# A change to a kernel

A Trainium2 kernel in Tile. Each change is traced through the code before it is run; then its result is given, and at the end why.

## The inputs

From the reference program:

~~~python
D_MODEL = 1024
BATCH = 1
SEQ = 1024
DEPTH = 2
DEC_BATCH = 8
DEC_SEQ = 1
PAST_LEN = 4096
PAGE_SIZE = 128
HEAD_DIM = 64
MIX_WIDTH = 384
N_GROUPS = MIX_WIDTH // HEAD_DIM
N_BRANCH = 4
CONV_WIDTH = 3
SWA_WINDOW = 128
SWA_Q_HEADS = 6
SWA_KV_HEADS = 2
SWA_REP = SWA_Q_HEADS // SWA_KV_HEADS
CHUNK = 128
DIL_GROUPS = ((128, 1), (512, 4), (2048, 16))
DIL_HEADS = N_GROUPS // len(DIL_GROUPS)
BLOCK = 128
ROPE_THETA = 10000.0
EPS = 1e-6
NEG_INF = -1e30
SPLIT_SIZES = (MIX_WIDTH, MIX_WIDTH, MIX_WIDTH, MIX_WIDTH,
               SWA_Q_HEADS * HEAD_DIM, SWA_KV_HEADS * HEAD_DIM, SWA_KV_HEADS * HEAD_DIM, MIX_WIDTH,
               MIX_WIDTH, MIX_WIDTH, MIX_WIDTH,
               MIX_WIDTH, MIX_WIDTH, MIX_WIDTH, MIX_WIDTH)
IN_COLS = sum(SPLIT_SIZES)
SPLIT_POINTS = tuple(int(s) for s in np.cumsum(SPLIT_SIZES)[:-1])
kernel_name = "hybrid_parallel_gated_mixers_step"
_drawn_inputs = setup_inputs
def setup_inputs(seed: int = 0) -> dict:
    key = jax.random.key(seed)
    ks = jax.random.split(key, 19)
    def nrm(k, shape, scale):
        return scale * jax.random.normal(k, shape, jnp.float32)
    n_swa = min(SWA_WINDOW, PAST_LEN)
    dil_rows = [min(w, PAST_LEN) for w, _ in DIL_GROUPS]
    return {
        "x_prompt": nrm(ks[0], (BATCH, SEQ, D_MODEL), 1.0),
        "x_sample": nrm(ks[1], (DEC_BATCH, DEC_SEQ, D_MODEL), 1.0),
        "state_conv": nrm(ks[2], (DEPTH, DEC_BATCH, CONV_WIDTH - 1, MIX_WIDTH), 0.5),
        "cache_swa_kv": nrm(ks[3], (DEPTH, DEC_BATCH, n_swa, 2, SWA_KV_HEADS, HEAD_DIM), 1.0),
        "cache_dil1_kv": nrm(ks[4], (DEPTH, DEC_BATCH, dil_rows[0], 2, DIL_HEADS, HEAD_DIM), 1.0),
        "cache_dil4_kv": nrm(ks[5], (DEPTH, DEC_BATCH, dil_rows[1], 2, DIL_HEADS, HEAD_DIM), 1.0),
        "cache_dil16_kv": nrm(ks[6], (DEPTH, DEC_BATCH, dil_rows[2], 2, DIL_HEADS, HEAD_DIM), 1.0),
        "norm_g": 1.0 + nrm(ks[7], (DEPTH, D_MODEL), 0.05),
        "w_in": nrm(ks[8], (DEPTH, D_MODEL, IN_COLS), D_MODEL ** -0.5),
        "conv_w": nrm(ks[9], (DEPTH, CONV_WIDTH, MIX_WIDTH), CONV_WIDTH ** -0.5),
        "attn_sinks": nrm(ks[10], (DEPTH, SWA_Q_HEADS), 1.0),
        "v_ln_g": 1.0 + nrm(ks[11], (DEPTH, MIX_WIDTH), 0.05),
        "v_ln_b": nrm(ks[12], (DEPTH, MIX_WIDTH), 0.02),
        "w_spatial": nrm(ks[13], (DEPTH, N_GROUPS, CHUNK, CHUNK), 0.5 * CHUNK ** -0.5),
        "b_spatial": 1.0 + nrm(ks[14], (DEPTH, N_GROUPS, CHUNK), 0.1),
        "w_branch": nrm(ks[15], (DEPTH, N_BRANCH, MIX_WIDTH, D_MODEL), MIX_WIDTH ** -0.5),
        "w_merge": nrm(ks[16], (DEPTH, D_MODEL, N_BRANCH * D_MODEL), D_MODEL ** -0.5),
        "w_out": nrm(ks[17], (DEPTH, D_MODEL, D_MODEL), D_MODEL ** -0.5),
        "final_norm_g": 1.0 + nrm(ks[18], (D_MODEL,), 0.05),
    }
def setup_inputs(seed=0):
    import zlib
    import numpy as np
    out = dict(_drawn_inputs(seed))
    spreads = {}
    factors = {'attn_sinks': 8.0, 'v_ln_b': 2.903}
    for name, (base, spread) in spreads.items():
        noise = np.random.default_rng([zlib.crc32(name.encode()), seed]).standard_normal(out[name].shape)
        drawn = base * np.exp(spread * noise) if base else spread * noise
        out[name] = __import__('jax').numpy.asarray(drawn.astype(out[name].dtype))
    for name, factor in factors.items():
        out[name] = (out[name] * factor).astype(out[name].dtype)
    return out
~~~

## The kernel

This version passes the check below. Parts that the changes do not touch are left out, as marked.

~~~python
from contextlib import ExitStack
import concourse.bass as bass
import concourse.tile as tile
from concourse import mybir
from concourse._compat import with_exitstack
F32 = mybir.dt.float32
F32R = mybir.dt.float32r
AF = mybir.ActivationFunctionType
ALU = mybir.AluOpType
AX = mybir.AxisListType
P = 128
DM = 1024
KT = 8
SEQ = 1024
NS = 8
T = SEQ + NS
CH = 344
NCH = 3
MIX = 384
IN_COLS = 5248
EPS = 1e-6
(A_B, A_C, A_H, A_G, S_Q, S_K, S_V, S_G, C_U, C_V, C_G, D_Q, D_K, D_V, D_G) = (
    0, 384, 768, 1152, 1536, 1920, 2048, 2176, 2560, 2944, 3328, 3712, 4096, 4480, 4864)
DIL = (1, 4, 16)
ROWS = (128, 512, 2048)
@with_exitstack
def kernel_body(ctx: ExitStack, tc: tile.TileContext, i, o, c):
    nc = tc.nc
# ... lines 29 to 35 stand in the diff
    psA = ctx.enter_context(tc.tile_pool(name="psA", bufs=4, space=bass.MemoryType.PSUM))
    psS = ctx.enter_context(tc.tile_pool(name="psS", bufs=2, space=bass.MemoryType.PSUM))
# ... lines 38 to 43 stand in the diff
        return psS.tile([P, 512], F32, tag="sc", name="sc")
    def pmisc():
        return psM.tile([P, 512], F32, tag="ms", name="ms")
    def ctmp(name):
# ... lines 48 to 53 stand in the diff
    sp.dma_start(band, c["band"])
    blk2 = cp.tile([P, P], F32, name="blk2")
    sp.dma_start(blk2, c["blk2"])
    onesm = cp.tile([P, P], F32, name="onesm")
# ... lines 58 to 62 left out
    epst = cp.tile([P, 1], F32, name="epst")
    pool.memset(epst, EPS)
    gcol = cp.tile([P, 2, KT], F32, name="gcol")
    sp.dma_start(gcol, i["norm_g"].rearrange("l (k p) -> p l k", p=P))
    def blkcols(n):
        return slice(NS + P * n, NS + P * (n + 1))
    pieces = []
# ... lines 70 to 73 left out
    for l in range(2):
        for nm, ov in (("cache_swa_kv", "swa_s"), ("cache_dil1_kv", "dil_s0")):
            for b0 in (0, 4):
                s_ = i[nm][l, b0:b0 + 4, 1:128].rearrange("b r t h d -> b (r t h d)")
                d_ = o[ov][l, b0:b0 + 4, 0:127].rearrange("b r t h d -> b (r t h d)")
                pieces.append((d_.rearrange("b (q n) -> b q n", q=4), s_.rearrange("b (q n) -> b q n", q=4)))
        for b in range(NS):
            s_ = flat(i["cache_dil4_kv"][l, b, 1:512])
            d_ = flat(o["dil_s1"][l, b, 0:511])
            flatcopy(d_, s_, 511 * 256)
            s_ = flat(i["cache_dil16_kv"][l, b, 1:2048])
            d_ = flat(o["dil_s2"][l, b, 0:2047])
            n = 2047 * 256 // 8
            for q in range(8):
                flatcopy(d_[q * n:(q + 1) * n], s_[q * n:(q + 1) * n], n)
        pieces.append((o["conv_s"][l, :, 0, :], i["state_conv"][l, :, 1, :]))
    pieces.reverse()
# ... lines 91 to 103 stand in the diff
        pool.tensor_tensor(lo, raw, hi.bitcast(F32), op=ALU.subtract)
        return hi, lo
    def win_cols(l, c0, n):
        return i["w_in"][l, :, c0:c0 + n].rearrange("(k p) m -> p k m", p=P)
    def w_std(src, kt):
        r = split_w([P, kt, P], [(lambda t: t, src)])
        copy_piece()
        return r
    def w_pair(l, c0, j):
        r = split_w([P, KT, P], [
            (lambda t: t[:, :, 0:64], win_cols(l, c0 + 64 * j, 64)),
            (lambda t: t[:, :, 64:128], win_cols(l, c0 + 192 + 64 * j, 64))])
        copy_piece()
        return r
    def mm_chunk(ps, w, kt, xh, xl, ch):
# ... lines 119 to 125 stand in the diff
        for ch in range(NCH):
            ps = pacc()
# ... lines 128 to 205 stand in the diff
                act.activation(q[:, cs], ps, AF.Copy)
            fm_tile(w, KT, hh, hl, ev)
            qs = slot(name + "s")
            for a in range(4):
                b = a ^ 1
                sp.dma_start(qs[a * 32:(a + 1) * 32, :], q[b * 32:(b + 1) * 32, :])
            dve.tensor_tensor(q, q, cosT, op=ALU.mult)
# ... lines 213 to 220 stand in the diff
            for k0 in range(0, KT, kk):
                dmas = []
                c0 = 0
                for col, n in srcs:
                    src = i["w_in"][l, k0 * P:(k0 + kk) * P, col:col + n].rearrange("(k p) m -> p k m", p=P)
                    dmas.append((lambda t, c0=c0, n=n: t[:, :, c0:c0 + n], src))
                    c0 += n
                ws.append(split_w([P, kk, N], dmas))
                copy_piece()
            for n in list(range(8)) + [8]:
                cols = blkcols(n) if n < 8 else slice(0, NS)
                M = P if n < 8 else NS
                ps = pacc()
# ... lines 234 to 240 stand in the diff
        vnat = [sl.tile([P, 2, 512], F32, tag="slot", name=f"vn{q}") for q in range(4)]
        vcs = slot("vcs")
        vsam, cvs = vcs[:NS, 0:512], vcs[:NS, 512:512 + MIX]
        def vdst(n):
# ... lines 245 to 253 stand in the diff
            sp.dma_start(vscr[n * P:(n + 1) * P, :], vdst(n))
        for nm, off in (("swa_p", 0), ("dil_p0", 128), ("dil_p1", 256), ("dil_p2", 384)):
            dst = o[nm][l, 0, :, 1].rearrange("t h d -> t (h d)")
            nb = dst.shape[0] // P
            for n in range(nb):
                sp.dma_start(dst[n * P:(n + 1) * P, :], vdst(8 - nb + n)[:, off:off + P])
            dst = o[nm.replace("_p", "_s")]
            dst = dst[l, :, dst.shape[2] - 1, 1].rearrange("b h d -> b (h d)")
            sp.dma_start(dst, vsam[:, off:off + P])
        def load_v(a):
# ... lines 264 to 292 stand in the diff
                lnr = sm.tile([P, 9], F32, tag="lnr", name="lnr")
                act.activation(lnr, lnmv[:, :, 1], AF.Sqrt, bias=epst)
                dve.reciprocal(lnr, lnr)
            v = cdst(n)
            dve.tensor_scalar(v, v, lnmv[:M, n, 0:1], lnr[:M, n:n + 1], op0=ALU.subtract, op1=ALU.mult)
# ... lines 298 to 305 stand in the diff
            for g in range(3):
                pe.transpose(ps[:, g * P:(g + 1) * P], wsp[:, g0 + g], ident)
            dve.tensor_copy(wsT[:, g0:g0 + 3], ps[:, :3 * P].rearrange("p (g t) -> p g t", g=3))
        pool.affine_select(wsT, wsT, pattern=[[0, 6], [1, P]], compare_op=ALU.is_ge, fill=0.0, base=0,
                           channel_multiplier=-1)
        yC = [slot(f"yC{j}") for j in range(3)]
        for j in range(3):
# ... lines 313 to 315 left out
            for n0 in (0, 4):
                ps = pmisc()
                for n in range(4):
                    for h in range(2):
                        g = 2 * j + h
                        pe.matmul(ps[h * 64:(h + 1) * 64, n * P:(n + 1) * P], cdst(n0 + n)[:, g * 64:(g + 1) * 64],
                                  wsT[:, g], start=True, stop=True)
# ... lines 323 to 328 stand in the diff
            kx = sl.tile([P, 8, P], F32, tag="slot", name="kx")
            for n0 in range(0, nb, 4):
                m = min(4, nb - n0)
                ps = pmisc()
# ... lines 333 to 339 left out
            kr = sm.tile([NS, P], F32, tag="kr", name="kr", bufs=2)
            dve.tensor_copy(kr, ps[:NS, :P])
            dst = o[nm.replace("_p", "_s")]
            dst = dst[l, :, dst.shape[2] - 1, 0].rearrange("b h d -> b (h d)")
# ... lines 344 to 353 left out
        def exps(s, nk, negm, den):
            for h in range(2):
                act.activation(s[:, h, :nk], s[:, h, :nk], AF.Exp, bias=negm[:, h:h + 1],
                               accum_out=den[:, h:h + 1])
# ... lines 358 to 366 left out
                for h in range(2):
                    pe.matmul(out[h * 64:(h + 1) * 64, :], vs[b][h], pt[:, (h * kb + b) * P:(h * kb + b + 1) * P],
                              start=(b == 0), stop=(b == kb - 1))
# ... lines 370 to 375 stand in the diff
        for n in range(8):
            nk = 256 if n else P
            mask = band if n else band[:, P:256]
            kcols = slice(NS + P * (n - 1), NS + P * (n + 1)) if n else blkcols(0)
# ... lines 380 to 398 left out
        def decode(kind, qs, ks, O):
            isB = kind == "B"
            sd = sm.tile([P, 3, 2, NS], F32, tag="sd", name="sd")
            sx = sl.tile([NS, 3, 2, P + 1], F32, tag="slot", name="sx")
            psn = pmisc()
            qscr = dscr(f"qscr{kind}{l}", [3, NS, P])
            kc = None
# ... lines 406 to 414 stand in the diff
                    kc = load_c(j, 0)
                ps = pmisc()
                pe.transpose(ps[:NS, :P], qs[j][:, 0:NS], ident)
# ... lines 418 to 424 stand in the diff
                                  qb.rearrange("p b (h d) -> p b h d", h=2), axis=AX.X, op=ALU.add)
                qk = sm.tile([P, NS], F32, tag="qk", name="qk")
                dve.tensor_tensor(qk, qs[j][:, 0:NS], ks[j][:, 0:NS], op=ALU.mult)
# ... lines 428 to 451 left out
            else:
                mm = sm.tile([NS, 2], F32, tag="dmm", name="dmm")
# ... lines 454 to 464 left out
            for j in range(3):
                for h in range(2):
                    pe.transpose(ps[:, (j * 2 + h) * NS:(j * 2 + h + 1) * NS], sx[:, j, h, 0:P], ident[:NS, :NS])
            pd = sm.tile([P, 3, 2, NS], F32, tag="pd", name="pd")
            dve.tensor_copy(pd.rearrange("p j h b -> p (j h b)"), ps[:, :48])
# ... lines 470 to 480 stand in the diff
                    else:
                        oj = po[hs, j * NS:(j + 1) * NS].unsqueeze(1)
                        pnj, pdj = pn[:, j:j + 1, h], pd[:, j:j + 1, h]
# ... lines 484 to 497 stand in the diff
            for nm, src, lst in (("dqs", dq, dqs), ("dks", dk, dks)):
                t = sm.tile([P, NS], F32, tag=f"{nm}{g}", name=f"{nm}{g}")
                dve.tensor_copy(t, src[:, 0:NS])
                lst.append(t)
# ... lines 502 to 540 left out
            elif g == 1:
                sv = sscr.rearrange("(b i r) c -> r i b c", b=2, i=P, r=4)
                for r in range(4):
# ... lines 544 to 549 stand in the diff
        mx = sm.tile([P, 8, 2], F32, tag="mx", name="mx", bufs=1)
        ew = sm.tile([P, 8, 3, 2], F32, tag="ew", name="ew", bufs=1)
        dw = sm.tile([P, 8, 3, 2], F32, tag="dwp", name="dwp", bufs=1)
# ... lines 553 to 561 left out
        ps = pmisc()
        pe.transpose(ps[:48, :P], ew.rearrange("p n g e -> p (n g e)"), ident)
        ewt = sm.tile([48, P], F32, tag="kr", name="ewt", bufs=2)
        dve.tensor_copy(ewt, ps[:48, :P])
        ascr = dscr(f"ascr{l}", [48, P])
# ... lines 567 to 626 stand in the diff
        def split_m(m, ch):
# ... lines 628 to 639 stand in the diff
                yh.append(th)
                yl.append(tl)
            for m in range(KT):
# ... lines 643 to 649 left out
                wg = w_std(i["w_merge"][l, :, n * DM + m * P:n * DM + (m + 1) * P].rearrange("(k p) m -> p k m", p=P), KT)
                if bi == 0:
# ... lines 652 to 657 stand in the diff
                    mm_chunk(pg, wg, KT, hh, hl, ch)
# ... lines 659 to 670 stand in the diff
            mh[m], ml[m] = slot(f"mh{m}", F32R), slot(f"ml{m}", F32R)
        for ch in range(NCH):
# ... lines 673 to 736 stand in the diff
_INS = ["x_prompt", "x_sample", "state_conv", "cache_swa_kv", "cache_dil1_kv", "cache_dil4_kv", "cache_dil16_kv",
        "norm_g", "w_in", "conv_w", "attn_sinks", "v_ln_g", "v_ln_b", "w_spatial", "b_spatial", "w_branch", "w_merge",
        "w_out", "final_norm_g"]
# ... lines 740 to 746 left out
def _constants():
# ... lines 748 to 752 left out
    cos, sin = np.cos(ang).astype(f), np.sin(ang).astype(f)
    q, k = np.arange(P)[:, None], np.arange(2 * P)[None, :]
    dist = q - k + P
    band = np.where((dist >= 0) & (dist <= P), f(0), f(-8e30)).astype(f)
    kk = np.arange(P)[None, :]
# ... lines 758 to 760 left out
def kernel(**inputs):
# ... lines 762 to 765 left out
    arrays, ins, outs, cons = {}, {}, {}, {}
    for name in _INS:
        a = np.ascontiguousarray(inputs[name])
        arrays[f"in_{name}_dram"] = a
        ins[name] = nc.dram_tensor(f"in_{name}_dram", a.shape, mybir.dt.from_np(a.dtype), kind="ExternalInput").ap()
    for name, a in _constants().items():
        arrays[f"const_{name}_dram"] = a
        cons[name] = nc.dram_tensor(f"const_{name}_dram", a.shape, F32, kind="ExternalInput").ap()
    for k, (name, shape) in enumerate(_OUTS):
        outs[name] = nc.dram_tensor(f"out_{k}_dram", shape, F32, kind="ExternalOutput").ap()
# ... lines 776 to 779 left out
~~~

## The check

Each version is built for the chip and then run in the instruction-level simulator with its race detector on. The run must end, and the outputs must be finite and agree with the reference within bounds. A version can fail by a data race, a semaphore race, a deadlock, NaN or inf, wrong values, a read of memory that it has not written, or a refusal by the build. The simulator fills memory that was never written with NaN and refuses most reads of bytes that still belong to an earlier tile. Tile gives a tile its slot at its first write; tiles of one tag take their slots in the order in which the code first writes them, while other ready work may be reordered; a deadlock over slots is found when the kernel is built.

## Change 1, to the kernel above

~~~diff
--- before.py
+++ after.py
@@ -29,7 +29,7 @@
     pe, act, dve, pool, sp = nc.tensor, nc.scalar, nc.vector, nc.gpsimd, nc.sync
     cp = ctx.enter_context(tc.tile_pool(name="cp", bufs=1))
     wp = ctx.enter_context(tc.tile_pool(name="wp", bufs=4))
-    sl = ctx.enter_context(tc.tile_pool(name="sl", bufs=35))
+    sl = ctx.enter_context(tc.tile_pool(name="sl", bufs=31))
     tp = ctx.enter_context(tc.tile_pool(name="tp", bufs=2))
     sm = ctx.enter_context(tc.tile_pool(name="sm", bufs=1))
     dr = ctx.enter_context(tc.tile_pool(name="dr", bufs=1, space=bass.MemoryType.DRAM))
@@ -38,6 +38,8 @@
     psM = ctx.enter_context(tc.tile_pool(name="psM", bufs=2, space=bass.MemoryType.PSUM))
     def slot(name, dt=F32):
         return sl.tile([P, T], dt, tag="slot", name=name)
+    def dec(shape, name):
+        return sl.tile(shape, F32, tag="dec", name=name, bufs=3)
     def pacc():
         return psA.tile([P, 512], F32, tag="acc", name="acc")
     def pscore():
@@ -48,6 +50,14 @@
         return tp.tile([P, CH], F32, tag="ct", name=name, bufs=4)
     def dscr(name, shape):
         return dr.tile(shape, F32, tag=name, name=name)
+    marks = []
+    nosync = mybir.DependencyInfo(mybir.DependencyClass.NoSync, mybir.DependencyReason.DATA)
+    def mark(ins):
+        marks.append(ins.ins)
+    def load(dst, src, dist):
+        d_ = sp.dma_start(dst, src)
+        if len(marks) >= dist:
+            tc.add_manual_dep(d_.ins, marks[-dist].name, nosync, reason="prefetch distance")
     ident = cp.tile([P, P], F32, name="ident")
     sp.dma_start(ident, c["ident"])
     band = cp.tile([P, 256], F32, name="band")
@@ -91,13 +101,12 @@
     nload = [0]
     def copy_piece():
         nload[0] += 1
-        if pieces and nload[0] > 6:
-            d_, s_ = pieces.pop()
-            sp.dma_start(d_, s_)
+        if pieces and nload[0] > 8:
+            load(*pieces.pop(), 2)
     def split_w(shape, dmas):
         raw = wp.tile(list(shape), F32, tag="wr", name="wr", bufs=2)
         for sel, src in dmas:
-            sp.dma_start(sel(raw), src)
+            load(sel(raw), src, 4)
         hi = wp.tile(list(shape), F32R, tag="wh", name="wh", bufs=4)
         act.activation(hi, raw, AF.Copy)
         lo = wp.tile(list(shape), F32R, tag="wl", name="wl", bufs=4)
@@ -119,7 +128,9 @@
         cs = slice(ch * CH, (ch + 1) * CH)
         hi, lo = w
         for k in range(kt):
-            pe.matmul(ps[:, :CH], hi[:, k], xh[k][:, cs], start=(k == 0), stop=False)
+            mm = pe.matmul(ps[:, :CH], hi[:, k], xh[k][:, cs], start=(k == 0), stop=False)
+            if k == 0 and kt == KT and ch == 0:
+                mark(mm)
             pe.matmul(ps[:, :CH], hi[:, k], xl[k][:, cs], start=False, stop=False)
             pe.matmul(ps[:, :CH], lo[:, k], xh[k][:, cs], start=False, stop=(k == kt - 1))
     def fm_tile(w, kt, xh, xl, consumer):
@@ -128,78 +139,83 @@
             mm_chunk(ps, w, kt, xh, xl, ch)
             consumer(ch, slice(ch * CH, (ch + 1) * CH), ps[:, :CH])
     xres = [dscr(f"xres{l}", [KT, P, T]) for l in range(2)]
-    xT = [slot(f"x0_{k}") for k in range(KT)]
-    xin = []
-    xs = slot("xs")[:NS, :DM]
-    sp.dma_start(xs, i["x_sample"].rearrange("b s d -> (b s) d"))
-    for n in range(8):
-        xb = slot(f"xin{n}")
-        sp.dma_start(xb[:, :DM], i["x_prompt"][0, n * P:(n + 1) * P, :])
-        xin.append(xb)
-    for k in range(KT):
-        ps = pmisc()
-        pe.transpose(ps[:, 0:NS], xs[:, k * P:(k + 1) * P], ident[:NS, :NS])
-        act.activation(xT[k][:, 0:NS], ps[:, 0:NS], AF.Copy)
-    for n0 in (0, 3, 6):
-        nb = min(3, 8 - n0)
-        for k in range(KT):
-            ps = pmisc()
-            for n in range(nb):
-                pe.transpose(ps[:, n * P:(n + 1) * P], xin[n0 + n][:, k * P:(k + 1) * P], ident)
-            dst = xT[k][:, NS + n0 * P:NS + (n0 + nb) * P]
-            if k % 2:
-                act.activation(dst, ps[:, :nb * P], AF.Copy)
-            else:
-                dve.tensor_copy(dst, ps[:, :nb * P])
-    def square_acc(acc, x, first):
+    def new_h(l):
+        return [[slot(f"h{l}{a}_{k}", F32R) for k in range(KT)] for a in "hl"]
+    def take_x(l, k, cs, x, h, ssq, eng):
+        act.activation(h[0][k][:, cs], x, AF.Identity, scale=gcol[:, l, k:k + 1])
+        dve.scalar_tensor_tensor(h[1][k][:, cs], x, gcol[:, l, k:k + 1], h[0][k].bitcast(F32)[:, cs],
+                                 op0=ALU.mult, op1=ALU.subtract)
+        square_acc(ssq[:, cs], x, k == 0, eng)
+    def square_acc(acc, x, first, eng):
         if first:
             act.activation(acc, x, AF.Square)
         else:
-            sq = ctmp("sq")
-            act.activation(sq, x, AF.Square)
-            dve.tensor_tensor(acc, acc, sq, op=ALU.add)
-    def norm_chunk(l, xt, ch, nh):
-        cs = slice(ch * CH, (ch + 1) * CH)
-        ps = pmisc()
-        pe.matmul(ps[:, :CH], onesm, ssq[:, cs], start=True, stop=True)
-        rs = rss[:, cs]
-        act.activation(rs, ps[:, :CH], AF.Sqrt, bias=epst, scale=1.0 / DM)
-        dve.reciprocal(rs, rs)
+            w = x.shape[1]
+            sq = tp.tile([P, 392], F32, tag="sq", name="sq", bufs=2)
+            act.activation(sq[:, :w], x, AF.Square)
+            eng.tensor_tensor(acc, acc, sq[:, :w], op=ALU.add)
+    xs = slot("xs")[:NS, :DM]
+    sp.dma_start(xs, i["x_sample"].rearrange("b s d -> (b s) d"))
+    xin = []
+    def load_x(n0, n1):
+        for n in range(n0, n1):
+            xb = slot(f"xin{n}")
+            sp.dma_start(xb[:, :DM], i["x_prompt"][0, n * P:(n + 1) * P, :])
+            xin.append(xb)
+    load_x(0, 3)
+    w_first = w_std(win_cols(0, S_K, P), KT)
+    load_x(3, 8)
+    ssq = slot("ssq0")
+    hh, hl = new_h(0)
+    for n0, n1 in ((0, 3), (3, 6), (6, 8)):
+        off = NS if n0 == 0 else 0
+        cs = slice(NS + n0 * P - off, NS + n1 * P)
+        w = cs.stop - cs.start
         for k in range(KT):
-            t = ctmp("hn")
-            dve.scalar_tensor_tensor(t, xt(k), gcol[:, l, k:k + 1], rs, op0=ALU.mult, op1=ALU.mult)
-            act.activation(nh[0][k][:, cs], t, AF.Copy)
-            eng = pool if k % 2 else dve
-            eng.tensor_tensor(nh[1][k][:, cs], t, nh[0][k].bitcast(F32)[:, cs], op=ALU.subtract)
-    def new_h(l):
-        return [[slot(f"h{l}{a}_{k}", F32R) for k in range(KT)] for a in "hl"]
-    ssq, rss = slot("ssq"), slot("rss")
-    hh, hl = new_h(0)
-    for ch in range(NCH):
-        cs = slice(ch * CH, (ch + 1) * CH)
-        for k in range(KT):
-            sp.dma_start(xres[0][k, :, cs], xT[k][:, cs])
-            square_acc(ssq[:, cs], xT[k][:, cs], k == 0)
-        norm_chunk(0, lambda k: xT[k][:, cs], ch, (hh, hl))
+            ks_ = slice(k * P, (k + 1) * P)
+            ps = pmisc() if k % 2 else pscore()
+            if off:
+                pe.transpose(ps[:, 0:NS], xs[:, ks_], ident[:NS, :NS])
+            for n in range(n0, n1):
+                c0 = off + (n - n0) * P
+                pe.transpose(ps[:, c0:c0 + P], xin[n][:, ks_], ident)
+            xt = tp.tile([P, 392], F32, tag="xr", name="xt", bufs=4)
+            dve.tensor_copy(xt[:, :w], ps[:, :w])
+            take_x(0, k, cs, xt[:, :w], (hh, hl), ssq, pool)
+            sp.dma_start(xres[0][k, :, cs], xt[:, :w])
     for l in range(2):
+        wk = w_first if l == 0 else w_std(win_cols(l, S_K, P), KT)
         cosT, sinT = slot("cosT"), slot("sinT")
-        sp.dma_start(cosT, c["cos"])
-        sp.dma_start(sinT, c["sin"])
+        load(cosT, c["cos"], 2)
+        load(sinT, c["sin"], 2)
+        rr, rtok = slot("rr"), sm.tile([P, 9], F32, tag="rtok", name="rtok", bufs=2)
+        pt_ = pmisc()
+        for n in range(9):
+            cols, M = (blkcols(n), P) if n < 8 else (slice(0, NS), NS)
+            pe.matmul(pt_[:M, n:n + 1], ssq[:, cols], onesm[:, 0:1], start=True, stop=True)
+        for ps_, M in ((slice(0, 8), P), (slice(8, 9), NS)):
+            act.activation(rtok[:M, ps_], pt_[:M, ps_], AF.Sqrt, bias=epst[:M], scale=1.0 / DM)
+            dve.reciprocal(rtok[:M, ps_], rtok[:M, ps_])
+        for ch in range(NCH):
+            cs = slice(ch * CH, (ch + 1) * CH)
+            ps = pmisc()
+            pe.matmul(ps[:, :CH], onesm, ssq[:, cs], start=True, stop=True)
+            act.activation(rr[:, cs], ps[:, :CH], AF.Sqrt, bias=epst, scale=1.0 / DM)
+            dve.reciprocal(rr[:, cs], rr[:, cs])
+            dve.tensor_tensor(cosT[:, cs], cosT[:, cs], rr[:, cs], op=ALU.mult)
+            pool.tensor_tensor(sinT[:, cs], sinT[:, cs], rr[:, cs], op=ALU.mult)
         cw = sm.tile([P, 3, 3], F32, tag="cw", name="cw")
         for t in range(3):
-            sp.dma_start(cw[:, :, t], i["conv_w"][l, t].rearrange("(j p) -> p j", p=P))
+            load(cw[:, :, t], i["conv_w"][l, t].rearrange("(j p) -> p j", p=P), 2)
         nsink = sm.tile([P, 3, 2], F32, tag="nsink", name="nsink")
         sink6 = sm.tile([P, 6], F32, tag="sink6", name="sink6")
-        sp.dma_start(sink6, i["attn_sinks"][l].partition_broadcast(P))
+        load(sink6, i["attn_sinks"][l].partition_broadcast(P), 2)
         dve.tensor_scalar(nsink, sink6.rearrange("p (h j) -> p j h", h=2), -1.0, None, op0=ALU.mult)
-        bsps = [sm.tile([P, P], F32, tag="bsp", name="bsp", bufs=3) for _ in range(3)]
         ws0 = sm.tile([P, 3], F32, tag="ws0", name="ws0")
         bview = i["b_spatial"][l].rearrange("(j h) t -> h j t", h=2)
         wview = i["w_spatial"][l].rearrange("(j h) t s -> h j (t s)", h=2)
         for h in range(2):
-            for j in range(3):
-                sp.dma_start(bsps[j][h * 64:(h + 1) * 64], bview[h, j].partition_broadcast(64))
-            sp.dma_start(ws0[h * 64:(h + 1) * 64], wview[h, :, 0].partition_broadcast(64))
+            load(ws0[h * 64:(h + 1) * 64], wview[h, :, 0].partition_broadcast(64), 2)
         def rope_tile(w, name):
             q = slot(name)
             def ev(ch, cs, ps):
@@ -213,8 +229,6 @@
             pool.tensor_tensor(qs, qs, sinT, op=ALU.mult)
             dve.tensor_tensor(q, q, qs, op=ALU.add)
             return q
-        kB = rope_tile(w_std(win_cols(l, S_K, P), KT), "kB")
-        qB = [rope_tile(w_pair(l, S_Q, j), f"qB{j}") for j in range(3)]
         def tm_group(srcs, kk, consumer):
             N = sum(n for _, n in srcs)
             ws = []
@@ -234,7 +248,9 @@
                 for k in range(KT):
                     hi, lo = ws[k // kk]
                     lh, ll = hh[k][:, cols], hl[k][:, cols]
-                    pe.matmul(ps[:M, :N], lh, hi[:, k % kk], start=(k == 0), stop=False)
+                    mm = pe.matmul(ps[:M, :N], lh, hi[:, k % kk], start=(k == 0), stop=False)
+                    if k == 0 and n % 4 == 0:
+                        mark(mm)
                     pe.matmul(ps[:M, :N], ll, hi[:, k % kk], start=False, stop=False)
                     pe.matmul(ps[:M, :N], lh, lo[:, k % kk], start=False, stop=(k == KT - 1))
                 consumer(n, M, ps[:M, :N])
@@ -245,9 +261,24 @@
             return vnat[n // 2][:, n % 2] if n < 8 else vsam
         def ev_v(off):
             def f(n, M, ps):
-                act.activation(vdst(n)[:, off:off + 256], ps, AF.Copy)
+                act.activation(vdst(n)[:, off:off + 256], ps, AF.Identity, scale=rtok[:M, n:n + 1])
             return f
+        kB = rope_tile(wk, "kB")
+        qB = [rope_tile(w_pair(l, S_Q, 0), "qB0")]
         tm_group([(S_V, P), (D_V, P)], 4, ev_v(0))
+        qB.append(rope_tile(w_pair(l, S_Q, 1), "qB1"))
+        cvt = [sl.tile([P, 2, MIX], F32, tag="slot", name=f"cv{q}") for q in range(4)]
+        lnst = sm.tile([P, 9, 6], F32, tag="lnst", name="lnst")
+        lnmv = sm.tile([P, 9, 2], F32, tag="lnmv", name="lnmv")
+        dve.memset(lnmv, 1.0)
+        def cdst(n):
+            return cvt[n // 2][:, n % 2] if n < 8 else cvs
+        def ev_c(n, M, ps):
+            act.activation(cdst(n), ps, AF.Identity, scale=rtok[:M, n:n + 1])
+            dve.bn_stats(lnst[:M, n], cdst(n))
+            dve.bn_aggr(lnmv[:M, n], lnst[:M, n])
+        tm_group([(C_V, MIX)], 2, ev_c)
+        qB.append(rope_tile(w_pair(l, S_Q, 2), "qB2"))
         tm_group([(D_V + P, 256)], 4, ev_v(256))
         vscr = dscr(f"vscr{l}", [SEQ, 512])
         for n in range(8):
@@ -264,29 +295,23 @@
             t = sl.tile([P, 8, P], F32, tag="slot", name=f"v{a}")
             src = vscr[:, a * P:(a + 1) * P]
             if a < 2:
-                sp.dma_start(t, src.rearrange("(n i) c -> i n c", i=P))
+                load(t, src.rearrange("(n i) c -> i n c", i=P), 2)
             elif a == 2:
                 v = src.rearrange("(b i r) c -> b i r c", b=2, i=P, r=4)
                 tv = t.rearrange("p (r b) c -> p r b c", b=2)
                 for b in range(2):
-                    sp.dma_start(tv[:, :, b], v[b])
+                    load(tv[:, :, b], v[b], 2)
             else:
-                sp.dma_start(t, src.rearrange("(t u) c -> t u c", u=8))
+                load(t, src.rearrange("(t u) c -> t u c", u=8), 2)
             return t
-        cvt = [sl.tile([P, 2, MIX], F32, tag="slot", name=f"cv{q}") for q in range(4)]
-        lnst = sm.tile([P, 9, 6], F32, tag="lnst", name="lnst")
-        lnmv = sm.tile([P, 9, 2], F32, tag="lnmv", name="lnmv")
-        dve.memset(lnmv, 1.0)
-        def cdst(n):
-            return cvt[n // 2][:, n % 2] if n < 8 else cvs
-        def ev_c(n, M, ps):
-            act.activation(cdst(n), ps, AF.Copy)
-            dve.bn_stats(lnst[:M, n], ps)
-            dve.bn_aggr(lnmv[:M, n], lnst[:M, n])
-        tm_group([(C_V, MIX)], 2, ev_c)
-        lngb = slot("lngb")
-        sp.dma_start(lngb[:, 0:MIX], i["v_ln_g"][l].partition_broadcast(P))
-        sp.dma_start(lngb[:, MIX:2 * MIX], i["v_ln_b"][l].partition_broadcast(P))
+        lngb, wsps = slot("lngb"), slot("wsp")
+        wsp = wsps[:, 0:6 * P].rearrange("p (g s) -> p g s", g=6)
+        bsps = [lngb[:, 6 * P:7 * P], lngb[:, 7 * P:8 * P], wsps[:, 6 * P:7 * P]]
+        for h in range(2):
+            for j in range(3):
+                load(bsps[j][h * 64:(h + 1) * 64], bview[h, j].partition_broadcast(64), 2)
+        load(lngb[:, 0:MIX], i["v_ln_g"][l].partition_broadcast(P), 2)
+        load(lngb[:, MIX:2 * MIX], i["v_ln_b"][l].partition_broadcast(P), 2)
         for n in range(9):
             M = P if n < 8 else NS
             if n == 0:
@@ -298,8 +323,7 @@
             dve.tensor_tensor(v, v, lngb[:M, 0:MIX], op=ALU.mult)
             dve.tensor_tensor(v, v, lngb[:M, MIX:2 * MIX], op=ALU.add)
         sp.dma_start(o["chunk_v_s"][l].rearrange("b s c -> (b s) c"), cvs)
-        wsp = sl.tile([P, 6, P], F32, tag="slot", name="wsp")
-        sp.dma_start(wsp, i["w_spatial"][l].rearrange("g t s -> t g s"))
+        load(wsp, i["w_spatial"][l].rearrange("g t s -> t g s"), 2)
         wsT = sl.tile([P, 6, P], F32, tag="slot", name="wsT")
         for g0 in (0, 3):
             ps = pmisc()
@@ -323,6 +347,7 @@
                 dve.tensor_tensor(yC[j][:, NS + n0 * P:NS + (n0 + 4) * P].rearrange("p (n t) -> p n t", n=4),
                                   ps.rearrange("p (n t) -> p n t", n=4),
                                   bsps[j].unsqueeze(1).to_broadcast([P, 4, P]), op=ALU.add)
+            pool.tensor_tensor(yC[j], yC[j], rr, op=ALU.mult)
         def cache_k(kt, nm):
             dst = o[nm][l, 0, :, 0].rearrange("t h d -> t (h d)")
             nb = dst.shape[0] // P
@@ -370,6 +395,11 @@
         def halves(t, sel):
             return [t[h * 64:(h + 1) * 64][sel] for h in range(2)]
         cache_k(kB, "swa_p")
+        qBs = []
+        for j in range(4):
+            t = sm.tile([P, NS], F32, tag=f"qbs{j}", name=f"qbs{j}")
+            dve.tensor_copy(t, (qB + [kB])[j][:, 0:NS])
+            qBs.append(t)
         OB = [slot(f"OB{j}") for j in range(3)]
         vB = load_v(0)
         stB = sm.tile([P, 8, 3, 4], F32, tag="stB", name="stB")
@@ -406,9 +436,9 @@
             def load_c(j, part):
                 nm = "cache_swa_kv" if isB else f"cache_dil{DIL[j]}_kv"
                 d = 1 if isB else DIL[j]
-                t = sl.tile([P, NS, P], F32, tag="slot", name=f"c{kind}{part}")
+                t = dec([P, NS, P], f"c{kind}{part}")
                 src = i[nm][l].rearrange("b (r q) t h d -> r q t b (h d)", q=d)[:, 0, part]
-                sp.dma_start(t, src)
+                load(t, src, 2)
                 return t
             for j in range(3):
                 if j == 0 or not isB:
@@ -418,7 +448,7 @@
                 qr = sm.tile([NS, P], F32, tag="kr", name="qr", bufs=2)
                 dve.tensor_copy(qr, ps[:NS, :P])
                 sp.dma_start(qscr[j], qr)
-                qb = sl.tile([P, NS, P], F32, tag="slot", name="qb")
+                qb = dec([P, NS, P], "qb")
                 sp.dma_start(qb, qscr[j].rearrange("b c -> (b c)").partition_broadcast(P))
                 pool.tensor_tensor(qb, qb, kc, op=ALU.mult)
                 dve.tensor_reduce(sd[:, j].rearrange("p h b -> p b h"),
@@ -470,11 +500,11 @@
             pn = sm.tile([NS, 3, 2, NS], F32, tag="pn", name="pn")
             dve.tensor_tensor(pn.rearrange("p j h b -> p (j h) b"), sx.rearrange("p j h k -> p (j h) k")[:, :, P].unsqueeze(2).to_broadcast([NS, 6, NS]),
                               ident[:NS, :NS].unsqueeze(1).to_broadcast([NS, 6, NS]), op=ALU.mult)
-            vcs_ = [load_c(j, 1) for j in range(1 if isB else 3)]
             po = pmisc()
-            for h in range(2):
-                hs = slice(h * 64, (h + 1) * 64)
-                for j in range(1 if isB else 3):
+            for j in range(1 if isB else 3):
+                vc = load_c(j, 1)
+                for h in range(2):
+                    hs = slice(h * 64, (h + 1) * 64)
                     if isB:
                         oj = po[hs, :3 * NS].rearrange("p (j b) -> p j b", b=NS)
                         pnj, pdj = pn[:, :, h], pd[:, :, h]
@@ -484,14 +514,61 @@
                     vo = h * 64 if isB else P + P * j + h * 64
                     pe.matmul(oj, vsam[:, vo:vo + 64], pnj, start=True, stop=False)
                     for b in range(NS):
-                        pe.matmul(oj[:, :, b], vcs_[j][:, b, hs], pdj[:, :, b], start=False, stop=(b == NS - 1))
+                        pe.matmul(oj[:, :, b], vc[:, b, hs], pdj[:, :, b], start=False, stop=(b == NS - 1))
             for j in range(3):
                 dve.tensor_copy(O[j][:, 0:NS], po[:, j * NS:(j + 1) * NS])
-        decode("B", qB, [kB] * 3, OB)
+        def ev_silu(y):
+            def f(ch, cs, ps):
+                g, t = ctmp("g"), ctmp("th")
+                dve.tensor_tensor(g, ps, rr[:, cs], op=ALU.mult)
+                act.activation(t, g, AF.Tanh, scale=0.5)
+                dve.scalar_tensor_tensor(t, t, 1.0, g, op0=ALU.add, op1=ALU.mult)
+                pool.tensor_tensor(y[:, cs], y[:, cs], t, op=ALU.mult)
+            return f
+        def ev_mul(y):
+            def f(ch, cs, ps):
+                dve.tensor_tensor(y[:, cs], y[:, cs], ps, op=ALU.mult)
+            return f
+        yscr = [dscr(f"yscr{l}_{n}", [3, P, T]) for n in range(4)]
+        for j in range(3):
+            fm_tile(w_std(win_cols(l, C_U + P * j, P), KT), KT, hh, hl, ev_mul(yC[j]))
+            fm_tile(w_std(win_cols(l, C_G + P * j, P), KT), KT, hh, hl, ev_silu(yC[j]))
+            sp.dma_start(yscr[2][j], yC[j])
+        def branch_a(j):
+            y, z = slot(f"yA{j}"), slot("z")
+            def ev_copy(ch, cs, ps, z=z):
+                dve.tensor_tensor(z[:, cs], ps, rr[:, cs], op=ALU.mult)
+            fm_tile(w_std(win_cols(l, A_C + P * j, P), KT), KT, hh, hl, ev_copy)
+            pool.tensor_tensor(z, z, rr, op=ALU.mult)
+            fm_tile(w_std(win_cols(l, A_H + P * j, P), KT), KT, hh, hl, ev_mul(z))
+            stt = sm.tile([16, P], F32, tag="kr", name="stt", bufs=2)
+            load(stt, i["state_conv"][l, :, :, j * P:(j + 1) * P].rearrange("b r c -> (b r) c"), 2)
+            ps = pmisc()
+            pe.transpose(ps[:, 0:16], stt, ident[:16, :16])
+            pe.transpose(ps[:NS, P:2 * P], z[:, 0:NS], ident)
+            pe.transpose(ps[:2, 2 * P:3 * P], z[:, T - 2:T], ident)
+            s2 = sm.tile([P, NS, 2], F32, tag="s2", name="s2")
+            dve.tensor_copy(s2.rearrange("p b r -> p (b r)"), ps[:, 0:16])
+            zos = sm.tile([NS, P], F32, tag="kr", name="zos", bufs=2)
+            dve.tensor_copy(zos, ps[:NS, P:2 * P])
+            sp.dma_start(o["conv_s"][l, :, 1, j * P:(j + 1) * P], zos)
+            zop = sm.tile([2, P], F32, tag="kr", name="zop", bufs=2)
+            dve.tensor_copy(zop, ps[:2, 2 * P:3 * P])
+            sp.dma_start(o["conv_p"][l, 0, :, j * P:(j + 1) * P], zop)
+            dve.tensor_scalar(y, z, cw[:, j, 2:3], None, op0=ALU.mult)
+            for t, d in ((1, 1), (0, 2)):
+                dve.scalar_tensor_tensor(y[:, NS + d:T], z[:, NS:T - d], cw[:, j, t:t + 1], y[:, NS + d:T],
+                                         op0=ALU.mult, op1=ALU.add)
+                dve.scalar_tensor_tensor(y[:, 0:NS], s2[:, :, t], cw[:, j, t:t + 1], y[:, 0:NS],
+                                         op0=ALU.mult, op1=ALU.add)
+            pool.tensor_tensor(y, y, rr, op=ALU.mult)
+            fm_tile(w_std(win_cols(l, A_B + P * j, P), KT), KT, hh, hl, ev_mul(y))
+            fm_tile(w_std(win_cols(l, A_G + P * j, P), KT), KT, hh, hl, ev_silu(y))
+            sp.dma_start(yscr[0][j], y)
         OD = []
         dqs, dks = [], []
         sscr = dscr(f"sscr{l}", [SEQ, 12])
-        for g in range(3):
+        def branch_d(g):
             dk = rope_tile(w_std(win_cols(l, D_K + P * g, P), KT), f"dk{g}")
             dq = rope_tile(w_std(win_cols(l, D_Q + P * g, P), KT), f"dq{g}")
             cache_k(dk, f"dil_p{g}")
@@ -544,6 +621,15 @@
                     sp.dma_start(sv[r][:, :, 4:8], std[:, 2 * r:2 * r + 2])
             else:
                 sp.dma_start(sscr.rearrange("(t u) c -> t u c", u=8)[:, :, 8:12], std)
+        branch_d(0)
+        decode("B", qBs[:3], [qBs[3]] * 3, OB)
+        for j in range(3):
+            fm_tile(w_pair(l, S_G, j), KT, hh, hl, ev_silu(OB[j]))
+            sp.dma_start(yscr[1][j], OB[j])
+        branch_a(0)
+        branch_d(1)
+        branch_a(1)
+        branch_d(2)
         decode("D", dqs, dks, OD)
         al = sm.tile([P, 8, 3, 4], F32, tag="al", name="al", bufs=1)
         sp.dma_start(al.rearrange("p n g c -> p n (g c)"), sscr.rearrange("(n i) c -> i n c", i=P))
@@ -567,60 +653,28 @@
         sp.dma_start(ascr, ewt)
         av = ascr.rearrange("(n g e) i -> g e n i", n=8, g=3, e=2)
         for g in range(3):
-            at = sl.tile([P, 8, P], F32, tag="slot", name="at")
+            at = dec([P, 8, P], "at")
             for e in range(2):
                 sp.dma_start(at[e * 64:(e + 1) * 64], av[g, e].partition_broadcast(64))
             dve.tensor_tensor(OD[g][:, NS:], OD[g][:, NS:], at.rearrange("p n i -> p (n i)"), op=ALU.mult)
-        def ev_silu(y):
+        branch_a(2)
+        def ev_gate(sg):
             def f(ch, cs, ps):
-                t = ctmp("th")
-                act.activation(t, ps, AF.Tanh, scale=0.5)
-                dve.scalar_tensor_tensor(t, t, 1.0, ps, op0=ALU.add, op1=ALU.mult)
-                dve.tensor_tensor(y[:, cs], y[:, cs], t, op=ALU.mult)
+                g, t = ctmp("g"), ctmp("th")
+                dve.tensor_tensor(g, ps, rr[:, cs], op=ALU.mult)
+                act.activation(t, g, AF.Tanh, scale=0.5)
+                dve.scalar_tensor_tensor(sg[:, cs], t, 1.0, g, op0=ALU.add, op1=ALU.mult)
             return f
-        def ev_mul(y):
-            def f(ch, cs, ps):
-                dve.tensor_tensor(y[:, cs], y[:, cs], ps, op=ALU.mult)
-            return f
-        yscr = [dscr(f"yscr{l}_{n}", [3, P, T]) for n in range(4)]
+        def load_y(n):
+            r = [dec([P, T], f"y{n}{j}") for j in range(3)]
+            for j in range(3):
+                load(r[j], yscr[n][j], 1)
+            return r
+        ynext = load_y(2)
         for j in range(3):
-            fm_tile(w_std(win_cols(l, C_U + P * j, P), KT), KT, hh, hl, ev_mul(yC[j]))
-            fm_tile(w_std(win_cols(l, C_G + P * j, P), KT), KT, hh, hl, ev_silu(yC[j]))
-            sp.dma_start(yscr[2][j], yC[j])
-        szt = slot("szt")
-        stt, zos = szt[:16, 0:MIX], szt[:NS, MIX:2 * MIX]
-        sp.dma_start(stt, i["state_conv"][l].rearrange("b r c -> (b r) c"))
-        for j in range(3):
-            y, z = slot(f"yA{j}"), slot("z")
-            def ev_copy(ch, cs, ps, z=z):
-                act.activation(z[:, cs], ps, AF.Copy)
-            fm_tile(w_std(win_cols(l, A_C + P * j, P), KT), KT, hh, hl, ev_copy)
-            fm_tile(w_std(win_cols(l, A_H + P * j, P), KT), KT, hh, hl, ev_mul(z))
-            ps = pmisc()
-            pe.transpose(ps[:, 0:16], stt[:, j * P:(j + 1) * P], ident[:16, :16])
-            pe.transpose(ps[:NS, P:2 * P], z[:, 0:NS], ident)
-            pe.transpose(ps[:2, 2 * P:3 * P], z[:, T - 2:T], ident)
-            s2 = sm.tile([P, NS, 2], F32, tag="s2", name="s2")
-            dve.tensor_copy(s2.rearrange("p b r -> p (b r)"), ps[:, 0:16])
-            dve.tensor_copy(zos[:, j * P:(j + 1) * P], ps[:NS, P:2 * P])
-            zop = sm.tile([2, P], F32, tag="kr", name="zop", bufs=2)
-            dve.tensor_copy(zop, ps[:2, 2 * P:3 * P])
-            sp.dma_start(o["conv_p"][l, 0, :, j * P:(j + 1) * P], zop)
-            dve.tensor_scalar(y, z, cw[:, j, 2:3], None, op0=ALU.mult)
-            for t, d in ((1, 1), (0, 2)):
-                dve.scalar_tensor_tensor(y[:, NS + d:T], z[:, NS:T - d], cw[:, j, t:t + 1], y[:, NS + d:T],
-                                         op0=ALU.mult, op1=ALU.add)
-                dve.scalar_tensor_tensor(y[:, 0:NS], s2[:, :, t], cw[:, j, t:t + 1], y[:, 0:NS],
-                                         op0=ALU.mult, op1=ALU.add)
-            fm_tile(w_std(win_cols(l, A_B + P * j, P), KT), KT, hh, hl, ev_mul(y))
-            fm_tile(w_std(win_cols(l, A_G + P * j, P), KT), KT, hh, hl, ev_silu(y))
-            sp.dma_start(yscr[0][j], y)
-        sp.dma_start(o["conv_s"][l, :, 1, :], zos)
-        for j in range(3):
-            fm_tile(w_pair(l, S_G, j), KT, hh, hl, ev_silu(OB[j]))
-            sp.dma_start(yscr[1][j], OB[j])
-        for j in range(3):
-            fm_tile(w_std(win_cols(l, D_G + P * j, P), KT), KT, hh, hl, ev_silu(OD[j]))
+            sg = slot(f"sg{j}")
+            fm_tile(w_std(win_cols(l, D_G + P * j, P), KT), KT, hh, hl, ev_gate(sg))
+            pool.tensor_tensor(OD[j], OD[j], sg, op=ALU.mult)
             sp.dma_start(yscr[3][j], OD[j])
         mg = [None] * KT
         mh, ml = [None] * KT, [None] * KT
@@ -628,12 +682,13 @@
             cs = slice(ch * CH, (ch + 1) * CH)
             act.activation(mh[m][:, cs], mg[m][:, cs], AF.Copy)
             dve.tensor_tensor(ml[m][:, cs], mg[m][:, cs], mh[m].bitcast(F32)[:, cs], op=ALU.subtract)
-        LATE = 3
-        for bi, n in enumerate((0, 2, 1, 3)):
+        LATE = KT
+        order = (2, 1, 0, 3)
+        for bi, n in enumerate(order):
             yh, yl = [], []
+            yy = ynext
             for j in range(3):
-                t = slot(f"y{n}{j}")
-                sp.dma_start(t, yscr[n][j])
+                t = yy[j]
                 th, tl = slot(f"yh{n}{j}", F32R), slot(f"yl{n}{j}", F32R)
                 act.activation(th, t, AF.Copy)
                 dve.tensor_tensor(tl, t, th.bitcast(F32), op=ALU.subtract)
@@ -652,6 +707,8 @@
                     mg[m] = slot(f"mg{m}")
                 if bi == 3 and m < KT - LATE:
                     mh[m], ml[m] = slot(f"mh{m}", F32R), slot(f"ml{m}", F32R)
+                if m == 4 and bi < 3:
+                    ynext = load_y(order[bi + 1])
                 for ch in range(NCH):
                     cs = slice(ch * CH, (ch + 1) * CH)
                     pg = pacc()
@@ -659,12 +716,13 @@
                     pp = pacc()
                     mm_chunk(pp, wpj, 3, yh, yl, ch)
                     t = ctmp("th")
-                    act.activation(t, pg[:, :CH], AF.Tanh, scale=0.5)
+                    dve.tensor_tensor(t, pg[:, :CH], rr[:, cs], op=ALU.mult)
+                    act.activation(t, t, AF.Tanh, scale=0.5)
                     if bi == 0:
                         dve.scalar_tensor_tensor(mg[m][:, cs], t, 1.0, pp[:, :CH], op0=ALU.add, op1=ALU.mult)
                     else:
                         dve.scalar_tensor_tensor(t, t, 1.0, pp[:, :CH], op0=ALU.add, op1=ALU.mult)
-                        dve.tensor_tensor(mg[m][:, cs], mg[m][:, cs], t, op=ALU.add)
+                        pool.tensor_tensor(mg[m][:, cs], mg[m][:, cs], t, op=ALU.add)
                     if bi == 3 and m < KT - LATE:
                         split_m(m, ch)
         for m in range(KT - LATE, KT):
@@ -673,64 +731,63 @@
             for m in range(KT - LATE, KT):
                 split_m(m, ch)
         NTAIL = 3
+        ssq = slot("ssq1")
         if l == 0:
-            ssq, rss = slot("ssq"), slot("rss")
+            nh = new_h(1)
         else:
             xT = [slot(f"xT{k}") for k in range(KT)]
+        def final_block(n):
+            M = P if n < 8 else NS
+            cols = blkcols(n) if n < 8 else slice(0, NS)
+            pr = pmisc()
+            pe.matmul(pr[:M, 0:1], ssq[:, cols], onesm[:, 0:1], start=True, stop=True)
+            rt = sm.tile([P, 1], F32, tag="rt", name="rt", bufs=3)
+            act.activation(rt[:M], pr[:M, 0:1], AF.Sqrt, bias=epst[:M], scale=1.0 / DM)
+            dve.reciprocal(rt[:M], rt[:M])
+            yt = slot("yt")
+            dst = o["y_prompt"][0, n * P:(n + 1) * P, :] if n < 8 else o["y_sample"].rearrange("b s d -> (b s) d")
+            for k0 in (0, 4):
+                fs = slice(k0 * P, (k0 + 4) * P)
+                ps = pacc()
+                for k in range(4):
+                    pe.transpose(ps[:M, k * P:(k + 1) * P], xT[k0 + k][:, cols], ident)
+                if k0:
+                    act.activation(yt[:M, fs], ps[:M, :], AF.Identity, scale=rt[:M])
+                    pool.tensor_tensor(yt[:M, fs], yt[:M, fs], fg[:M, fs], op=ALU.mult)
+                else:
+                    dve.scalar_tensor_tensor(yt[:M, fs], ps[:M, :], rt[:M], fg[:M, fs], op0=ALU.mult, op1=ALU.mult)
+                sp.dma_start(dst[:, fs], yt[:M, fs])
         def wout(m):
             return w_std(i["w_out"][l, :, m * P:(m + 1) * P].rearrange("(k p) m -> p k m", p=P), KT)
         def wout_chunk(m, w, ch):
             cs = slice(ch * CH, (ch + 1) * CH)
-            xr = tp.tile([P, CH], F32, tag="xr", name="xr", bufs=3)
-            sp.dma_start(xr, xres[l][m, :, cs])
+            xr = tp.tile([P, 392], F32, tag="xr", name="xr", bufs=4)[:, :CH]
+            load(xr, xres[l][m, :, cs], 2)
             ps = pacc()
             mm_chunk(ps, w, KT, mh, ml, ch)
             dst = xr if l == 0 else xT[m][:, cs]
             dve.scalar_tensor_tensor(dst, ps[:, :CH], 0.25, xr, op0=ALU.mult, op1=ALU.add)
             if l == 0:
                 sp.dma_start(xres[1][m, :, cs], dst)
-                square_acc(ssq[:, cs], dst, m == 0)
-        def xload(ch):
-            def f(k):
-                t = tp.tile([P, CH], F32, tag="xr", name="xn", bufs=3)
-                sp.dma_start(t, xres[1][k, :, ch * CH:(ch + 1) * CH])
-                return t
-            return f
+                take_x(1, m, cs, dst, nh, ssq, pool)
+            else:
+                square_acc(ssq[:, cs], dst, m == 0, dve)
         for m in range(KT - NTAIL):
             w = wout(m)
             for ch in range(NCH):
                 wout_chunk(m, w, ch)
         wt_ = [wout(m) for m in range(KT - NTAIL, KT)]
-        if l == 0:
-            nh = new_h(1)
+        if l == 1:
+            fg = slot("fg")
+            load(fg[:, :DM], i["final_norm_g"].partition_broadcast(P), 4)
         for ch in range(NCH):
             for m in range(KT - NTAIL, KT):
                 wout_chunk(m, wt_[m - KT + NTAIL], ch)
-            if l == 0:
-                norm_chunk(1, xload(ch), ch, nh)
+            if l == 1:
+                for n in ((8, 0, 1), (2, 3, 4), (5, 6, 7))[ch]:
+                    final_block(n)
         if l == 0:
             hh, hl = nh
-    fg = slot("fg")
-    sp.dma_start(fg[:, :DM], i["final_norm_g"].partition_broadcast(P))
-    for n in [8] + list(range(8)):
-        M = P if n < 8 else NS
-        cols = blkcols(n) if n < 8 else slice(0, NS)
-        yt = slot("yt")
-        for k0 in (0, 4):
-            ps = pmisc()
-            for k in range(4):
-                pe.transpose(ps[:M, k * P:(k + 1) * P], xT[k0 + k][:, cols], ident)
-            act.activation(yt[:M, k0 * P:(k0 + 4) * P], ps[:M, :], AF.Copy)
-        sq = slot("ysq")
-        ss = sm.tile([P, 1], F32, tag="ss", name="ss")
-        act.activation(sq[:M, :DM], yt[:M, :DM], AF.Square, accum_out=ss[:M])
-        act.activation(ss[:M], ss[:M], AF.Sqrt, bias=epst[:M], scale=1.0 / DM)
-        dve.reciprocal(ss[:M], ss[:M])
-        dve.scalar_tensor_tensor(yt[:M, :DM], yt[:M, :DM], ss[:M], fg[:M, :DM], op0=ALU.mult, op1=ALU.mult)
-        if n < 8:
-            sp.dma_start(o["y_prompt"][0, n * P:(n + 1) * P, :], yt[:, :DM])
-        else:
-            sp.dma_start(o["y_sample"].rearrange("b s d -> (b s) d"), yt[:NS, :DM])
     while pieces:
         d_, s_ = pieces.pop()
         sp.dma_start(d_, s_)
~~~

### Trace

1. Hunks in order.
 - Pool `sl` goes from `bufs=35` to `bufs=31`. A helper `dec` adds tag `dec`, 3 buffers. `mark`/`load` add NoSync edges to DMAs. `copy_piece` starts after 8 loads, and `split_w` loads at distance 4.
 - The prologue drops `xT` and transposes straight to `h`, with tags `xr` (4 x 392) and `sq` (2 x 392). The rsqrt is no longer in `h`; it lives in `rr` (a slot tile) and `rtok`, and scales `cosT`, `sinT` and the evacuations.
 - `bsp` leaves `sm`; `bsps` become views of `lngb` and `wsps`. Ropes interleave with the V and C_V groups.
 - `yC` gains a multiply by `rr`. `qBs` copies appear. Decode loads use `dec`. `branch_a` and `branch_d` become functions in a new order.
 - The merge takes y from `dec` and scales by `rr`. `LATE = KT`. The tail uses `final_block`.

2. Space. A slot is 1032*4 = 4128 bytes. `sl` went from 35*4128 = 144480 to 31*4128 + 3*4128 = 140352, a fall of 4128. `tp`: `xr` goes from 3*1376 = 4128 to 4*1568 = 6272 and `sq` adds 3136, so +5280. `sm`: `bsp` -1536, `rtok` +128, `qbs` +128, `rt` +96, `ss` -32 (32-byte padding). The sum is -192 bytes, so the size is no worse than that of a version that builds.

3. Operands. Are new GpSimd operands ever in PSUM? `pool.tensor_tensor(yC[j], yC[j], rr, ...)`, the `take_x` accumulate (`acc`, `sq`), `sinT`, `mg` with `t`, and `yt` with `fg` are all SBUF. PSUM operands stay with ACT and DVE, one tensor from PSUM per instruction, which agrees with the PSUM rules of the Trainium skill (GpSimd has no PSUM access).

4. Values. `h = x*g` without 1/rms; q and k take it through `cosT`, `sinT`; v and C_V through `rtok`. For branch A, `z` is (C*rr)*H then times `rr`, and `y` is again times `rr` before `ev_mul`; each projection has its factor. `yC` gets `rr` once for C_U. `ssq` is read before its name is rebound to `ssq1`. These are consistent.

5. Prologue slots: `xs` 1, `xin` 8, `ssq0` 1, `hh`+`hl` 16 = 26, then `cosT`, `sinT`, `rr` = 29, under 31. Afterwards `xs`, `xin` and `ssq0` have no further readers and go, leaving 16+3 = 19.

6. Slots up to `qB2`: 19, plus `kB`, `qB0` = 21, `vnat` 4 and `vcs` = 26, `qB1` = 27 (its `qs` is temporary), `cvt` 4 = 31. Now `qB.append(rope_tile(w_pair(l, S_Q, 2), "qB2"))` first-writes a 32nd tile. Does it stop here? Its three chunks hold three of four `acc` buffers. The next group, `tm_group([(D_V + P, 256)], 4, ev_v(256))`, first-writes no slot tile: `vnat` was begun by `ev_v(0)`. One `acc` buffer suffices to cycle n = 0..8, and its loads depend on `marks[-4]`, the first C_V mark. If scheduled ahead, it lets the DMAs from `vdst(n)` finish and frees four `vnat` slots. Ready work may be reordered, so this point is tight but not circular.

7. Slots at `yC`, assuming all four `vnat` tiles are free. Held:
 - `hh`, `hl`: 16, read by all later projections.
 - `cosT`, `sinT`, `rr`: 3, the first two for the ropes in `branch_d`, `rr` for all later gates. Running 19.
 - `kB`, `qB0..2`: 4, for `cache_k`, `qBs` and the attention loop. Running 23.
 - `vcs`: 1, `vsam` being read in both decodes. Running 24.
 - `cvt`: 4, read by the spatial matmuls for every `j`. Running 28.
 - `lngb`, `wsps`: 2. Formerly `lngb` ended with layer norm and `wsp` with its transposes. Now `bsps = [lngb[:, 6 * P:7 * P], lngb[:, 7 * P:8 * P], wsps[:, 6 * P:7 * P]]`, and `bsps[j]` is read by the instructions writing `yC[j]`. Running 30.
 - `wsT`: 1, read by those matmuls. Running 31.
 `yC[0]` is the 32nd, and all three `yC` bring the need to 34.

8. Can any of the 31 be released before `yC[0]` has a slot? `cvt` and `wsT` need matmuls for j = 0, 1, 2: two block-half PSUM tiles per `j`, six in all, from `pmisc`, which has `bufs=2`. Each is evacuated by `dve.tensor_tensor(yC[j][:, NS + n0 * P:...` and so waits for the slot. `lngb` waits on the writes of `yC[0]` and `yC[1]`, `wsps` on those of `yC[2]`. Circular so far.

9. Could attention run early and free `kB` or `qB`? `cache_k(kB, "swa_p")` first-writes `kx`, and `OB` and `load_v(0)` follow, all tag `slot`, all later in code than `yC`. Tiles of one tag are first written in code order, so these queue behind `yC[0]`. The score products cannot all finish, needing `vB` and `OB`. `branch_d` ropes and both decodes (`sx` is tag `slot`) queue likewise, so `cosT`, `sinT` and `vcs` stay. The unprinted lines at the top of the `yC` loop cannot end the lifetimes listed, since every later reader is printed.

10. Cross-check on the passing version at `yC`: 16 + `cosT`, `sinT` + four q/k + `vcs` + four `cvt` + `wsT` + three `yC` = 31 with `lngb` and `wsp` already released, and 35 buffers. The count agrees with that version building. The change adds `rr`, `lngb` and `wsps` to the held set (34) while cutting four buffers.

11. Remaining places. Decode B on `dec`: `kc` is held while successive `qb` pass, two of three live; `vc` follows. `load_y` takes three `dec` tiles after the previous y's were split to `yh`/`yl`. In `branch_a`, `stt`, `zos`, `zop` share `kr` with two buffers; each is short-lived. The NoSync edges point backward to already traced matmuls. None of these is reached before step 7, the NoSync edges apart.

12. Weighing. Step 6 is a tight point that reordering can pass; step 7 is certain on every schedule, since it already assumes the most favourable releases. The forecast is a deadlock over the 31 `slot` buffers at the first write of `yC[0]` in layer 0, found when the kernel is built.

Verdict before the run: it deadlocks (chance of passing: 6 in 100).

### Result

The version deadlocked.

~~~text
DeadlockException: Deadlock detected!
Tile qk_3499 (needed by I-3500, InstTensorTensor from kernel.py::457) is waiting for a slot of tag 'qk' (without tag= or offset=, a tile's tag is its name) of pool 'sm' (bufs=1); all of that tag's slots are held by qk_3487.
Tile s_1858 (needed by I-1863, InstCustomDveAnt from kernel.py::376) is waiting for a slot of tag 's' (without tag= or offset=, a tile's tag is its name) of pool 'tp' (bufs=2); all of that tag's slots are held by s_1806, s_1832.
Tile sc_1885 (needed by I-1887, InstMatmult from kernel.py::374) is waiting for a slot of tag 'sc' (without tag= or offset=, a tile's tag is its name) of pool 'psS' (bufs=2); all of that tag's slots are held by sc_1859, sc_1860.
Tile yC0_1707 (needed by I-1712, InstTensorScalarPtr from kernel.py::339) is waiting for a slot of tag 'slot' of pool 'sl' (bufs=31); all of that tag's slots are held by cosT_422, cv0_999, cv1_1000, cv2_1001, cv3_1002, h0h_0_124, h0h_1_125, h0h_2_126, h0h_3_127, h0h_4_128, h0h_5_129, h0h_6_130, h0h_7_131, h0l_0_132, h0l_1_133, h0l_2_134, h0l_3_135, h0l_4_136, h0l_5_137, h0l_6_138, h0l_7_139, kB_476, lngb_1653, qB0_570, qB1_912, qB2_1291, rr_426, sinT_423, vcs_475, wsT_1695, wsp_1654.
Tile ms_1723 (needed by I-1724, InstMatmult from kernel.py::345) is waiting for a slot of tag 'ms' (without tag= or offset=, a tile's tag is its name) of pool 'psM' (bufs=2); all of that tag's slots are held by ms_1710, ms_1713.
Tile acc_2737 (needed by I-2738, InstMatmult from kernel.py::131) is waiting for a slot of tag 'acc' (without tag= or offset=, a tile's tag is its name) of pool 'psA' (bufs=4); all of that tag's slots are held by acc_2525, acc_2551, acc_2577, acc_2711.
Tile wh_3079 (needed by I-3080, InstActivation from kernel.py::111) is waiting for a slot of tag 'wh' (without tag= or offset=, a tile's tag is its name) of pool 'wp' (bufs=4); all of that tag's slots are held by wh_2706, wh_2791, wh_2892, wh_2977.
[cut]
~~~

## Trying a fix

Steps 7 and 8 found it: `yC0_1707` needs a 32nd slot while the 31 listed holders include `lngb_1653`, `wsp_1654` and `wsT_1695`. The layer-0 tail has the same slip: 16 `mh`/`ml`, `ssq1` and 16 `nh` make 33. Idle `dec` buffers can supply both.

~~~diff
--- before.py
+++ after.py
@@ -39,6 +39,6 @@
     def slot(name, dt=F32):
         return sl.tile([P, T], dt, tag="slot", name=name)
-    def dec(shape, name):
-        return sl.tile(shape, F32, tag="dec", name=name, bufs=3)
+    def dec(shape, name, dt=F32):
+        return sl.tile(shape, dt, tag="dec", name=name, bufs=3)
     def pacc():
         return psA.tile([P, 512], F32, tag="acc", name="acc")
@@ -305,5 +305,5 @@
                 load(t, src.rearrange("(t u) c -> t u c", u=8), 2)
             return t
-        lngb, wsps = slot("lngb"), slot("wsp")
+        lngb, wsps = dec([P, T], "lngb"), dec([P, T], "wsp")
         wsp = wsps[:, 0:6 * P].rearrange("p (g s) -> p g s", g=6)
         bsps = [lngb[:, 6 * P:7 * P], lngb[:, 7 * P:8 * P], wsps[:, 6 * P:7 * P]]
@@ -325,5 +325,5 @@
         sp.dma_start(o["chunk_v_s"][l].rearrange("b s c -> (b s) c"), cvs)
         load(wsp, i["w_spatial"][l].rearrange("g t s -> t g s"), 2)
-        wsT = sl.tile([P, 6, P], F32, tag="slot", name="wsT")
+        wsT = dec([P, 6, P], "wsT")
         for g0 in (0, 3):
             ps = pmisc()
@@ -726,6 +726,7 @@
                     if bi == 3 and m < KT - LATE:
                         split_m(m, ch)
-        for m in range(KT - LATE, KT):
+        for m in range(KT - LATE, KT - 1):
             mh[m], ml[m] = slot(f"mh{m}", F32R), slot(f"ml{m}", F32R)
+        mh[KT - 1], ml[KT - 1] = dec([P, T], "mhd", F32R), dec([P, T], "mld", F32R)
         for ch in range(NCH):
             for m in range(KT - LATE, KT):
~~~

At `yC` the slot tiles become 28 plus 3, exactly 31; the tail becomes 14 + 1 + 16 = 31. Three `dec` buffers serve `lngb`, `wsps`, `wsT`, then the decodes; the last y tiles are split before `mhd` and `mld` need two. Space is unchanged. The merge also needs 17 + 8 + 6 = 31, and attention 31 before early `yC` releases. An unprinted slot tile is the main risk, so a pass is likely but not sure. Chance of passing: 76 in 100.

The patched version passed the check.

The run confirms that moving `lngb`, `wsp` and `wsT` cures the fault, though the patched version was not run on a chip. While all three hold a `dec` buffer, no decode tile can take one. "The layer-0 tail has the same slip" is false: 33 is reached only if no `mh`/`ml` goes first. The last two `nh` tiles can wait, their inputs in three of four `xr` buffers. No run tested that hunk alone.

## Why change 1 failed

The rule comes from the check's own text: a slot is taken at first write, in code order within a tag. So later `slot` tiles, such as `kx` and `OB`, cannot overtake `yC0`. Before the change `bsp` had its own `sm` tag, so `lngb` and `wsp` ended earlier; `rr` did not exist, and there were 35 buffers.

On a chip. The build stops while the instructions are being ordered, so no program exists and nothing reaches a chip.

The trace in hindsight. The forecast was right, and steps 7 and 8 decided it.

Step 2 is false: "The sum is -192 bytes". Its own items give -4128 + 5280 - 1216 = -64.

Step 4 misorders branch A: the code multiplies `z` by `rr` the second time before `ev_mul(z)` brings in H. The factors are the same.

Step 8 leaves out a tile per `j` beside its "two block-half PSUM tiles per `j`, six in all". In the message `ms_1710` comes after `yC0_1707` and before `I-1712`, which belongs to the left-out lines at the top of the loop, and `ms_1713` and `ms_1723` follow for the two halves. So j = 0 takes three, which only tightens the ring.

Step 9 is false in "since every later reader is printed". Part of the attention body, where `qB` would be read, is left out, and the printed `qBs` copies are not that reader. The message settles the point by listing `qB0` to `qB2` and `kB` as held.

Step 6's doubt is settled: `qB2_1291` holds a slot and no `vnat` tile does, so the build got past that point.

Steps 7 and 10 overstate the need as 34. By step 8's own reading `lngb` is last read by the writes of `yC[1]`, so its slot can pass to `yC[2]` and the printed readers ask for at most 33. The forecast does not depend on this, since `yC0` already lacks a slot as the 32nd.

Step 11 named no second fault, and the patched version showed none. Its "None of these is reached before step 7" holds, the NoSync edges apart, in code order only: `qk_3487`, a tile that `decode` writes, already holds its slot in the message.

To carry over. When a change cuts a tag's buffers, adds tiles to the tag or lengthens the lives of its tiles, count the live tiles at each first write of that tag. Where they fill the buffers, check whether any holder can be released without that write or a later first write of the tag.
